# Start of the PEER phase: bank assignment of the first-round gate groups, accumulator start, and the peeled first batch across the tensor, scalar and vector engines

A Trainium2 kernel in raw Bass, reviewed for correctness before it was run.

## The reference

~~~python
import math
import jax, jax.numpy as jnp
from jax import lax
import numpy as np
D_MODEL = 1024
BATCH = 1
SEQ = 512
DEPTH = 2
N_MIXERS = 2
N_CONV = (DEPTH + 1) // 2
N_ATTN = DEPTH // 2
CONV_WIDTH = 31
N_HEADS = 16
HEAD_DIM = D_MODEL // N_HEADS
BLOCK_Q = 128
PEER_HEADS = 8
PEER_DQ = 256
PEER_DQH = PEER_DQ // 2
N_KEYS = 128
N_EXPERTS = N_KEYS * N_KEYS
PEER_TOPK = 16
PEER_CHUNK = 128
ADA_CHUNKS = 6
EPS = 1e-6
kernel_name = 'hybrid_conv_stickbreak_peer_adaln'
def _rmsnorm(x, g):
    x32 = x.astype(jnp.float32)
    y = x32 * lax.rsqrt(jnp.mean(x32 * x32, axis=-1, keepdims=True) + EPS)
    return y.astype(x.dtype) * g
def _layernorm(x, g, b):
    x32 = x.astype(jnp.float32)
    mu = jnp.mean(x32, axis=-1, keepdims=True)
    var = jnp.mean(jnp.square(x32 - mu), axis=-1, keepdims=True)
    y = (x32 - mu) * lax.rsqrt(var + EPS)
    return y.astype(x.dtype) * g + b
def _conformer_conv(h, w_in, b_in, w_dw, b_dw, ln_g, ln_b, w_out, b_out):
    a, gate = jnp.split(h @ w_in + b_in, 2, axis=-1)
    u = a * jax.nn.sigmoid(gate)
    u = lax.conv_general_dilated(
        u, w_dw[:, None, :], window_strides=(1,),
        padding=[(CONV_WIDTH - 1, 0)],
        dimension_numbers=('NWC', 'WIO', 'NWC'),
        feature_group_count=D_MODEL) + b_dw
    u = jax.nn.silu(_layernorm(u, ln_g, ln_b))
    return u @ w_out + b_out
def _stick_breaking_attention(h, w_qkv, w_o):
    B, S, _ = h.shape
    qkv = (h @ w_qkv).reshape(B, S, 3, N_HEADS, HEAD_DIM)
    q = jnp.transpose(qkv[:, :, 0], (0, 2, 1, 3))
    k = jnp.transpose(qkv[:, :, 1], (0, 2, 1, 3))
    v = jnp.transpose(qkv[:, :, 2], (0, 2, 1, 3))
    scale = 1.0 / math.sqrt(HEAD_DIM)
    outs = []
    for blk in range(S // BLOCK_Q):
        q0 = blk * BLOCK_Q
        kend = q0 + BLOCK_Q
        qb = q[:, :, q0:kend]
        kb = k[:, :, :kend]
        vb = v[:, :, :kend]
        z = jnp.einsum('bhqd,bhkd->bhqk', qb, kb).astype(jnp.float32) * scale
        t_idx = q0 + jnp.arange(BLOCK_Q)[:, None]
        s_idx = jnp.arange(kend)[None, :]
        mask = s_idx < t_idx
        log_beta = jax.nn.log_sigmoid(z)
        log_1m = jnp.where(mask, -jax.nn.softplus(z), 0.0)
        log_w = log_beta + lax.cumsum(log_1m, axis=3, reverse=True) - log_1m
        a = jnp.where(mask, jnp.exp(log_w), 0.0).astype(vb.dtype)
        outs.append(jnp.einsum('bhqk,bhkd->bhqd', a, vb))
    o = jnp.concatenate(outs, axis=2)
    o = jnp.transpose(o, (0, 2, 1, 3)).reshape(B, S, N_HEADS * HEAD_DIM)
    return o @ w_o
def _peer(h, w_q, sub_keys, u_tab, v_tab):
    B, S, D = h.shape
    T = B * S
    hf = h.reshape(T, D)
    q = (hf @ w_q).reshape(T, PEER_HEADS, 2, PEER_DQH)
    s = jnp.einsum('thcd,hcnd->thcn', q, sub_keys).astype(jnp.float32)
    top_s, top_i = lax.top_k(s, PEER_TOPK)
    cand = (top_s[:, :, 0, :, None] + top_s[:, :, 1, None, :]).reshape(
        T, PEER_HEADS, PEER_TOPK * PEER_TOPK)
    best_s, best_c = lax.top_k(cand, PEER_TOPK)
    i1 = jnp.take_along_axis(top_i[:, :, 0], best_c // PEER_TOPK, axis=-1)
    i2 = jnp.take_along_axis(top_i[:, :, 1], best_c % PEER_TOPK, axis=-1)
    experts = i1 * N_KEYS + i2
    gates = jax.nn.softmax(best_s, axis=-1).astype(h.dtype)
    n_chunk = T // PEER_CHUNK
    hk = PEER_HEADS * PEER_TOPK
    xs = hf.reshape(n_chunk, PEER_CHUNK, D)
    es = experts.reshape(n_chunk, PEER_CHUNK, hk)
    gs = gates.reshape(n_chunk, PEER_CHUNK, hk)
    def chunk(args):
        xc, ec, gc = args
        u_sel = u_tab[ec]
        act = jax.nn.gelu(jnp.einsum('tkd,td->tk', u_sel, xc), approximate=False) * gc
        return jnp.einsum('tk,tkd->td', act, v_tab[ec])
    y = lax.map(chunk, (xs, es, gs))
    return y.reshape(B, S, D)
def setup_inputs(seed: int = 0) -> dict:
    key = jax.random.key(seed)
    ks = jax.random.split(key, 24)
    D = D_MODEL
    n = jax.random.normal
    f = jnp.float32
    inv = D ** -0.5
    return {
        'x': n(ks[0], (BATCH, SEQ, D), f),
        'c': n(ks[1], (BATCH, D), f),
        'ada_w': n(ks[2], (DEPTH, D, ADA_CHUNKS * D), f) * (0.5 * inv),
        'ada_b': n(ks[3], (DEPTH, ADA_CHUNKS * D), f) * 0.01,
        'norm_mix_g': 1.0 + 0.02 * n(ks[4], (DEPTH, D), f),
        'norm_ffn_g': 1.0 + 0.02 * n(ks[5], (DEPTH, D), f),
        'cv_w_in': n(ks[6], (N_CONV, D, 2 * D), f) * inv,
        'cv_b_in': n(ks[7], (N_CONV, 2 * D), f) * 0.01,
        'cv_w_dw': n(ks[8], (N_CONV, CONV_WIDTH, D), f) * CONV_WIDTH ** -0.5,
        'cv_b_dw': n(ks[9], (N_CONV, D), f) * 0.01,
        'cv_ln_g': 1.0 + 0.02 * n(ks[10], (N_CONV, D), f),
        'cv_ln_b': n(ks[11], (N_CONV, D), f) * 0.01,
        'cv_w_out': n(ks[12], (N_CONV, D, D), f) * inv,
        'cv_b_out': n(ks[13], (N_CONV, D), f) * 0.01,
        'sb_w_qkv': n(ks[14], (N_ATTN, D, 3 * N_HEADS * HEAD_DIM), f) * inv,
        'sb_w_o': n(ks[15], (N_ATTN, N_HEADS * HEAD_DIM, D), f) * (N_HEADS * HEAD_DIM) ** -0.5,
        'pk_w_q': n(ks[16], (DEPTH, D, PEER_HEADS * PEER_DQ), f) * inv,
        'pk_keys': n(ks[17], (DEPTH, PEER_HEADS, 2, N_KEYS, PEER_DQH), f) * PEER_DQH ** -0.5,
        'pk_u': n(ks[18], (DEPTH, N_EXPERTS, D), f) * inv,
        'pk_v': n(ks[19], (DEPTH, N_EXPERTS, D), f),
        'final_g': 1.0 + 0.02 * n(ks[20], (D,), f),
    }
def reference(x, c, ada_w, ada_b, norm_mix_g, norm_ffn_g, cv_w_in, cv_b_in, cv_w_dw,
              cv_b_dw, cv_ln_g, cv_ln_b, cv_w_out, cv_b_out, sb_w_qkv, sb_w_o,
              pk_w_q, pk_keys, pk_u, pk_v, final_g):
    c_act = jax.nn.silu(c)
    for i in range(DEPTH):
        mod = (c_act @ ada_w[i] + ada_b[i])[:, None, :]
        sh1, sc1, g1, sh2, sc2, g2 = jnp.split(mod, ADA_CHUNKS, axis=-1)
        h = _rmsnorm(x, norm_mix_g[i]) * (1.0 + sc1) + sh1
        j = i // N_MIXERS
        if i % N_MIXERS == 0:
            m = _conformer_conv(h, cv_w_in[j], cv_b_in[j], cv_w_dw[j], cv_b_dw[j],
                                cv_ln_g[j], cv_ln_b[j], cv_w_out[j], cv_b_out[j])
        else:
            m = _stick_breaking_attention(h, sb_w_qkv[j], sb_w_o[j])
        x = x + g1 * m
        h = _rmsnorm(x, norm_ffn_g[i]) * (1.0 + sc2) + sh2
        x = x + g2 * _peer(h, pk_w_q[i], pk_keys[i], pk_u[i], pk_v[i])
    return _rmsnorm(x, final_g)
_drawn_inputs = setup_inputs
def setup_inputs(seed=0):
    import zlib
    import numpy as np
    out = dict(_drawn_inputs(seed))
    spreads = {}
    factors = {'norm_mix_g': 2.736,
     'cv_b_in': 4.221,
     'cv_b_dw': 3.205,
     'cv_ln_g': 2.922,
     'cv_ln_b': 4.126,
     'cv_b_out': 3.014,
     'final_g': 2.939}
    for name, (base, spread) in spreads.items():
        noise = np.random.default_rng([zlib.crc32(name.encode()), seed]).standard_normal(out[name].shape)
        drawn = base * np.exp(spread * noise) if base else spread * noise
        out[name] = __import__('jax').numpy.asarray(drawn.astype(out[name].dtype))
    for name, factor in factors.items():
        out[name] = (out[name] * factor).astype(out[name].dtype)
    return out
~~~

## The kernel before

This version passed the check below.

Parts that the change does not touch are left out, as marked.

~~~python
from contextlib import ExitStack, contextmanager
import concourse.bass as bass
from concourse import mybir
F32 = mybir.dt.float32
I32 = mybir.dt.int32
U32 = mybir.dt.uint32
U16 = mybir.dt.uint16
BF16 = mybir.dt.bfloat16
ALU = mybir.AluOpType
ACT = mybir.ActivationFunctionType
AX = mybir.AxisListType
P = 128
D = 1024
SEQ = 512
DEPTH = 2
KB = D // P
TILES = SEQ // P
HALF = 2 * P
WIDTH = 31
HEADS = 16
HD = D // HEADS
PAIRS = HEADS // 2
PH = 8
NK = 128
TOPK = 16
PICKS = PH * TOPK
MANY, FEW = 3, 4
CAND = MANY * TOPK + (TOPK - MANY) * FEW
assert (MANY + 1) * (FEW + 1) > TOPK
EPS = 1e-6
LOWEST = -3.0e38
NC = 256
CHUNK = KB * NC
UR = 8
VR = 4
BATCH = 8
BATCHES = PICKS // BATCH
ROUNDS = 2
ROUND = NK // ROUNDS
GROUP = 8
GROUPS = HALF // GROUP
SPARE = 2
QUAD = 4
PER_BATCH = NK // (2 * BATCHES)
COLS = {}
# ... lines 46 to 50 left out
N_COLS = _at
ADA_CHUNKS = 6 * D // NC
STRIP = 32
STRIPS = P // STRIP
NOW = 8
QKV = [kind * 4 + j for j in range(4) for kind in range(3)]
BEGIN = [8, 0, 4] + QKV[3:]
AMID = (4, 8)
REST = [_i for _i in QKV if _i not in AMID]
FIRST = 6
CHAIN = ([("glu", 0, h, i) for h in range(2) for i in range(8)] +
# ... lines 62 to 66 left out
NUMBER = {_c: _n for _n, _c in enumerate(CHAIN)}
LATE, SPARES = 6, 6
BESIDE = ({("glu", 0, 0, _i): [(0, _n) for _n in range(NOW + max(2 * _i - 2, 0), NOW + max(2 * _i, 1))] for _i in range(1, 8)} |
# ... lines 70 to 72 left out
AHEAD_AT = NUMBER["qkv", 1, 0, BEGIN[0]]
DURING = 96
BEFORE = 2
V_BEHIND = (1, 2, 3, 5, 6, 7)
V_STEP = len(V_BEHIND)
V_UPTO = (0, 1, 3, 4, 6)
assert V_STEP * BATCHES == DURING and DURING % BATCH == 0 and PICKS - DURING == BEFORE * BATCH + HEADS
ADA = [_a for _c in CHAIN for _a in BESIDE.get(_c, ())]
OF_ADA = {_a: _n for _n, _a in enumerate(ADA)}
SH1, SC1, G1, SH2, SC2, G2 = range(0, ADA_CHUNKS, D // NC)
class Steps:
# ... lines 84 to 103 left out
    @contextmanager
    def loop(self, times, per, start=0):
        base, static = self.count, self.static
        with self.engine.Fori(start, start + times) as i:
# ... lines 108 to 112 left out
def build(nc, a, out):
    with ExitStack() as ctx:
        def sb(name, shape, dt=F32):
            return ctx.enter_context(nc.sbuf_tensor(name, shape, dt))
        def ps(name):
            return ctx.enter_context(nc.psum_tensor(name, [P, 512], F32))
        def sem(name):
            return ctx.enter_context(nc.semaphore(name))
# ... lines 121 to 196 left out
        PAST = WIDTH - 1
        LONG = PAST + SEQ
# ... lines 199 to 205 left out
        chosen_of = [r[:, 1024:1536].bitcast(BF16).rearrange("p (k n) -> p k n", k=TOPK) for r in rank_room]
        gates_0 = region[:, SPARE * HALF:].rearrange("p (i t) -> p i t", t=HALF)
        gates_1 = region[:, 0:ROUND * HALF].rearrange("p (q i r) -> p q i r", i=ROUND, r=QUAD)
        out_e = [ps(f"out_e{i}") for i in range(4)]
        acc = [ps("acc0"), ps("acc1")]
        mid = [ps("mid0"), ps("mid1")]
        turned = [acc[0], acc[1], mid[1]]
        UNITS = 2 * HEADS
        AFTER = FIRST
        PROJECTED = ((0, 1), (2,), (3, 4), (5,), (6, 7), (8,), (), ())
        def keys_seen(tt):
            return (2 + tt + 1) * P
        first_banks = [mid, [acc[1], out_e[3]]]
        first_turned = [out_e[2:4], acc]
        turned_picks = [out_e[0][:, 0:HALF], out_e[0][:, HALF:2 * HALF], out_e[1][:, 0:HALF]]
        mean, var = out_e[1][:, 0:HALF], out_e[2][:, 0:HALF]
        mean_part, var_part = out_e[1][:, HALF:2 * HALF], out_e[2][:, HALF:2 * HALF]
        def col(name, i=None, n=1):
            at, size = COLS[name]
            return cols[:, at:at + size] if i is None else cols[:, i + at:i + at + n]
        cols_in, b_out_in, final_in, keys_in = map(sem, ("cols_in", "b_out_in", "final_in", "keys_in"))
        x_in = [sem(f"x_in{h}") for h in range(2)]
        consts_ready = sem("consts_ready")
        weights_in = [sem(f"weights_in{i}") for i in range(2)]
        bias_in = sem("bias_in")
# ... lines 231 to 268 left out
        LAST = (2, 3, 0, 1)
        CREDIT = 2
        U_CREDIT, V_CREDIT = BATCH, BATCH
# ... lines 272 to 279 left out
        BEGUN = norm_no(1, 0, 0, 0) // 2
# ... lines 281 to 283 left out
        xn_next = scratch[:, D:2 * D]
        def normed_rows(h, which, tt):
            return h_rows[:, tt, :] if which and h else xn
        def pair_rows(tt):
            return (xn, xn_next)[tt]
        pair_banks = [mid, out_e[0:2]]
        N_NORMS = 4 * 2 * DEPTH
        PK = {(l, h): half_no(l, h) * 8 for l in range(DEPTH) for h in range(2)}
        quarters = [slice(0, KB // 2), slice(KB // 2, KB)]
        block = ctx.enter_context(nc.Block())
        EIGHTH = 8
        ITERS = GROUPS // EIGHTH
        OWN = GROUPS - ITERS
        def own_no(n):
            return n // EIGHTH * (EIGHTH - 1) + n % EIGHTH
        def group_of(m):
            return m // (EIGHTH - 1) * EIGHTH + m % (EIGHTH - 1)
        def by_pool(n):
            return n % EIGHTH == EIGHTH - 1
        def dense_no(l, g, i=0):
            return (l * ROUNDS + g) * ROUND + i
        @block.sync
        def _(sp):
            sp.dma_start(cols[:, :], a["cols"]).then_inc(cols_in, 16)
            src = {("ada", 0): a["ada0"], ("ada", 1): a["ada1"], ("glu", 0): a["w_in"], ("out", 0): a["w_out"],
                   ("pk", 0): a["pk0"], ("qkv", 1): a["w_qkv"], ("out", 1): a["w_o"], ("pk", 1): a["pk1"]}
            def load(n):
                stage, l, h, i = CHAIN[n]
                if n - AHEAD_AT in (0, 1):
                    sp.wait_ge(vtab_used, l * NK - 1 + n % 2)
                elif n >= 2:
                    sp.wait_ge(acc_full, n - 1)
                else:
                    sp.wait_ge(now_used, n + 1)
                sp.dma_start(weights[:, n % 2, :], src[stage, l][i, :, :]).then_inc(weights_in[n % 2], 16)
            def load_ada(l, i):
                n = OF_ADA[l, i]
                sp.wait_ge(*((ada_used, n - 1) if n >= 2 else (now_used, NOW)))
                sp.dma_start(ada_slots[n % 2], src["ada", l][i, :, :]).then_inc(ada_in[n % 2], 16)
            def load_late():
                for n in range(LATE):
                    if n < 2:
                        sp.wait_ge(acc_full, AHEAD_AT - 1 + (AHEAD_AT + n) % 2)
                    else:
                        sp.wait_ge(late_used, n - 1)
                    sp.dma_start(weights[:, n % 2, :], a["ada1"][ADA_CHUNKS - LATE + n, :, :]).then_inc(late_in[n % 2], 16)
            def tables(l):
                def u_in_(i, s):
                    sp.dma_start(weights[:, s, 0:D], a["u_t"][bass.ds(i + l * NK, 1), :, :].rearrange("a p n -> p (a n)")
                                 ).then_inc(utab_in[s], 16)
                def v_in_(i, s):
                    sp.dma_start(weights[:, s, D:2 * D], a["pk_v"][bass.ds((i + l * NK) * NK, NK), :]).then_inc(vtab_in[s], 16)
                for s in range(2):
                    if l == 0:
# ... lines 338 to 344 left out
                def pair(i, more):
                    for s in range(2):
                        n = i * 2 + s + dense_no(l, 0)
                        if s == 0 or more:
                            sp.wait_ge(e_dots_full, n)
                            u_in_(i * 2 + (s + 1), 1 - s)
                        sp.wait_ge(vtab_used, n - 1)
                        v_in_(i * 2 + s, s)
                if l < DEPTH - 1:
# ... lines 354 to 399 left out
        def _(pool):
# ... lines 401 to 423 left out
            def v_row(q, b, par, r):
                pool.wait_ge(v_used, (b + q * BATCHES) * BATCH + (r + 1 + V_CREDIT - VR))
                steps.apart()
                nc.gpsimd.indirect_dma_start(v_rows[:, r % VR, :], None, a["pk_v"], bass.IndirectOffsetOnAxis(
                    ap=idx_now[:, 1, par, r:r + 1], axis=0)).then_inc(v_in[r % VR], 16)
            def indices(q, b, par, dst):
                pool.wait_ge(*((u_used, (b + q * BATCHES) * BATCH + (1 + U_CREDIT - BATCH)) if dst == 0 else
                               (v_used, (b + q * BATCHES) * BATCH + (1 + V_CREDIT - BATCH))))
                steps.apart()
                stage_indices(q, b, par, dst)
            def uneven(q, t):
                more = t + 1 < BATCHES
                if more:
# ... lines 437 to 445 left out
            def v_batch(q, b, par):
                indices(q, b, par, 1)
                for r in range(BATCH):
                    v_row(q, b, par, r)
            def both(q, b, par, after, between={}):
                indices(q, b, par, 1)
                if after:
# ... lines 453 to 459 left out
            def eighth_hots(l, j):
                n = j * EIGHTH + EIGHTH - 1
                if j:
                    pool.wait_ge(gates_full, l * ROUNDS * GROUPS + CREDIT + n - EIGHTH + 1)
                else:
                    pool.wait_ge(picks_t_ready, l + 1)
                for t in range(GROUP):
                    key_1, key_2, gate = (pick_t[:, m, n * GROUP + t:n * GROUP + t + 1] for m in range(3))
# ... lines 468 to 470 left out
            def number_places(l):
                if l:
                    pool.wait_ge(v_used, 2 * l * PICKS + V_CREDIT)
                nc.gpsimd.iota(iota_places, pattern=[[1, TOPK], [0, 4 * TOPK]], base=0, channel_multiplier=0,
                               allow_small_or_imprecise_dtypes=True).then_inc(iota_ready, 1)
# ... lines 476 to 544 left out
        def _(pe):
# ... lines 546 to 658 left out
            def strips_summed(h, to, full, n):
                pe.wait_ge(part_ready, 2 * h + n + 1)
                nc.tensor.matmul(to, strips[:, 0:1].to_broadcast([P, P]), ln_rstd, start=True, stop=True).then_inc(full, 1)
            def mean_sum(h):
                strips_summed(h, mean, mean_full, 0)
            def variance_sum(h):
                strips_summed(h, var, var_full, 1)
            def conv_out(h, i):
# ... lines 667 to 674 left out
                by_token("out", 0, h, i, lhs, b_out_row)
            def score(l, h, i, bank=None):
                n = i + PK[l, h]
                to = mid[i % 2] if bank is None else bank
# ... lines 679 to 822 left out
                    by_token("out", 1, h, i, lambda k, tt: q_t[:, k, tt * P:(tt + 1) * P])
            def peer(l):
                pe.wait_ge(scores_ready, PK[l, 1] + PH + CREDIT)
                pe.wait_ge(looked_up, PK[l, 0] + PH)
                pe.wait_ge(picks_ready, 4 * l + 2)
                pe.wait_ge(ada_ready, 3)
                pe.wait_ge(h_rows_ready, 2 * l + 2)
                for m in range(3):
                    for tt in range(2):
                        src = pick_key[:, tt, m, :] if m < 2 else pick_gate[:, 0, tt, :]
                        last = nc.tensor.transpose(turned_picks[m][:, tt * P:(tt + 1) * P], src, ident[:, :])
                last.then_inc(picks_t_full, 1)
                def clear(c):
                    nc.tensor.matmul(out_e[c][:, :], zero_row[0:1, :], zero_row[0:1, 0:1].to_broadcast([1, 512]), start=True, stop=False)
                clear(2)
                def first_gates(n):
                    m = own_no(n)
                    if by_pool(n):
                        pe.wait_ge(pool_hots_ready, l * ITERS + n // EIGHTH + 1)
                        ones, twos = pool_hot1, pool_hot2
                    else:
                        pe.wait_ge(hots_ready, l * (OWN + GROUPS) + m + 1)
                        pe.wait_ge(hots_weighed, l * OWN + m + 1)
                        ones, twos = hot1[:, m % 2], hot2[:, m % 2]
                    pe.wait_ge(gates_ready, l * ROUNDS * GROUPS + n + 1)
                    for t in range(GROUP):
                        first = t if t < GROUP // 2 else t - 1
# ... lines 850 to 852 left out
                def gates_group(i, s):
                    n = i * 2 + (l * ROUNDS * GROUPS + s)
                    pe.wait_ge(hots_ready, i * 2 + (l * ROUNDS * GROUPS + s + 1 - (l + 1) * ITERS))
                    pe.wait_ge(gates_ready, n + 1)
                    for t in range(GROUP):
                        last = nc.tensor.matmul(mid[s][:, t * ROUND:(t + 1) * ROUND], hot2[:, s, t, :], hot1[:, s, t, :],
                                                start=True, stop=True)
                    last.then_inc(gates_full, 1)
                def u_block(pair, s):
                    pe.wait_ge(utab_in[s], pair * 16 + (dense_no(l, 0) // 2 + 1) * 16)
                    n = pair * 2 + (dense_no(l, 0) + s)
                    if type(n) is not int or n >= 2:
                        pe.wait_ge(e_gelu_ready, n - 1)
                    for k in range(KB):
                        last = nc.tensor.matmul(acc[s][:, 0:HALF], weights[:, s, k * P:(k + 1) * P], h_t[:, k, :],
                                                start=k == 0, stop=k == KB - 1)
                    last.then_inc(e_dots_full, 1)
                def v_part(pair, s, tt, stop=False):
                    if tt == 0:
                        pe.wait_ge(vtab_in[s], pair * 16 + (dense_no(l, 0) // 2 + 1) * 16)
                        pe.wait_ge(e_act_ready, pair * 2 + (dense_no(l, 0) + s + 1))
                    for c in range(2):
                        last = nc.tensor.matmul(out_e[2 * tt + c][:, :], e_act[:, s, tt * P:(tt + 1) * P],
                                                weights[:, s, D + c * 512:D + (c + 1) * 512], start=False, stop=stop)
                    return last
                def v_block(pair, s):
                    v_part(pair, s, 0)
                    v_part(pair, s, 1).then_inc(vtab_used, 1)
                u_block(0, 0)
                for n in range(GROUPS):
                    first_gates(n)
                pe.wait_ge(picks_t_ready, l + 1)
                for c in range(2):
                    clear(c)
                pe.wait_ge(gates_ready, (l * ROUNDS + 1) * GROUPS + CREDIT)
                clear(3)
                with pe.Fori(0, ROUND // 4) as i:
                    for n in range(2):
                        u_block(i * 2 + n, 1)
                        gates_group(i + GROUPS // 2, n)
                        v_block(i * 2 + n, 0)
                        u_block(i * 2 + (n + 1), 0)
                        v_block(i * 2 + n, 1)
                with pe.Fori((ROUNDS - 1) * ROUND // 2, NK // 2 - 1) as pair:
                    for s in range(2):
                        u_block(pair + s, 1 - s)
                        v_block(pair, s)
                u_block(NK // 2 - 1, 1)
                v_part(NK // 2 - 1, 0, 0)
                v_part(NK // 2 - 1, 1, 0, True).then_inc(v_half, 1)
                v_part(NK // 2 - 1, 0, 1).then_inc(vtab_used, 1)
                v_part(NK // 2 - 1, 1, 1, True).then_inc(vtab_used, 1)
            pe.wait_ge(c_pad_ready, 1)
            for i in range(NOW):
                pe.wait_ge(now_in[i], 16)
                ada_chunk(i, now[i], out_e[0], i == 0).then_inc(now_used, 1)
# ... lines 909 to 956 left out
            for n in range(LATE):
                pe.wait_ge(late_in[n % 2], 16 * (n // 2 + 1))
                ada_chunk(ADA_CHUNKS - LATE + n, weights[:, n % 2, :], out_e[0], False).then_inc(late_used, 1)
            ada_bias_in(2, out_e[0])
            spread_columns(2, acc[1])
# ... lines 962 to 985 left out
        def _(act):
# ... lines 987 to 1022 left out
            def pair_norm(h):
# ... lines 1024 to 1026 left out
                for tt in range(2):
                    take_pair(h, tt)
            def norm(l, h, which, between=None, query=None, scores_of=None):
                act.wait_ge(mod_ready, 3 if l else 1 + which)
                act.wait_ge(rstd_ready, root_no(l, h, which) + 1)
# ... lines 1032 to 1066 left out
            def square_dev(h):
                for n, blocks in enumerate(quarters):
                    act.wait_ge(centred, 2 * h + n + 1)
                    nc.scalar.activation(c_sq[:, blocks, :], c_ts[h][:, blocks, :], ACT.Square).then_inc(squared, 1)
            def deviation(h):
                act.wait_ge(var_full, h + 1)
# ... lines 1073 to 1088 left out
            def first_attention():
# ... lines 1090 to 1106 left out
                def pair_out(pair):
                    act.wait_ge(o_full, pair + 1)
                    nc.scalar.activation(q_t[:, pair, :], mid[pair % 2][:, 0:HALF], ACT.Copy).then_inc(o_ready, 1)
                sigmoids(0)
                for pair in range(PAIRS):
# ... lines 1112 to 1119 left out
            def second_attention():
# ... lines 1121 to 1137 left out
                def pair_out(pair):
                    act.wait_ge(o_full, PAIRS + pair + 1)
                    nc.scalar.activation(q_t[:, pair, :], mid[0][:, 0:HALF], ACT.Copy).then_inc(o_ready, 1)
                act.wait_ge(looked_up, PK[1, 0] + FIRST)
                sigmoids(0)
# ... lines 1143 to 1150 left out
            def take_q(l, h, i):
                act.wait_ge(acc_full, full("pk", l, h, i))
                nc.scalar.activation(qs[:, i % 2, :], acc[NUMBER["pk", l, h, i] % 2][:, :], ACT.Copy).then_inc(acc_free, 1)
            def take_scores(l, h, i, bank=None):
                act.wait_ge(scores_full, PK[l, h] + i + 1)
                nc.scalar.activation(scores[h][:, :, i * (2 * NK):(i + 1) * (2 * NK)],
# ... lines 1157 to 1176 left out
            def exps(l, h):
                for tt in range(2):
                    j = 2 * half_no(l, h) + tt
                    act.wait_ge(best_ready, j + 1)
                    nc.scalar.activation(pick_gate[:, h, tt, :], pick_gate[:, h, tt, :], ACT.Exp).then_inc(exp_ready, 1)
            def row_gelu(q, b):
                act.wait_ge(dots_ready, b + (q * BATCHES + 1))
                at = bass.ds(b * BATCH, BATCH)
                nc.scalar.activation(acts[:, at], dots[:, at], ACT.Gelu).then_inc(gelu_ready, 1)
            def peer(l):
                act.wait_ge(picks_t_full, l + 1)
                nc.scalar.activation(pick_t[:, 2, :], turned_picks[2], ACT.Copy)
                nc.scalar.activation(pick_t[:, 0:2, :].rearrange("p m t -> p (m t)"), out_e[0][:, :], ACT.Copy).then_inc(picks_t_ready, 1)
                exps(l, 1)
                def take_gates(g, i, s):
                    act.wait_ge(gates_full, i * 2 + ((l * ROUNDS + g) * GROUPS + s + 1 + CREDIT))
                    if g == 0:
                        for c, bank in enumerate(first_banks[s]):
                            last = nc.scalar.activation(
                                gates_0[:, :, (2 * i + s) * GROUP + c * (GROUP // 2):(2 * i + s) * GROUP + (c + 1) * (GROUP // 2)],
                                bank[:, :].rearrange("p (t i) -> p i t", i=NK)[:, c * ROUND:(c + 1) * ROUND, :], ACT.Copy)
                        last.then_inc(gates_ready, 1)
                    else:
                        act.wait_ge(e_act_ready, i * 4 + (dense_no(l, 0) + 2 * s + 1))
                        nc.scalar.activation(gates_1[:, bass.ds(i * (2 * SPARE) + s * SPARE, SPARE), :, :],
                                             mid[s][:, :].rearrange("p (q r i) -> p q i r", q=SPARE, r=QUAD), ACT.Copy
                                             ).then_inc(gates_ready, 1)
                def weigh_hots(m):
                    act.wait_ge(hots_marked, l * OWN + m + 1)
                    for t in range(GROUP // 2, GROUP):
                        token = group_of(m) * GROUP + t
                        last = nc.scalar.activation(hot1[:, m % 2, t, :], hot1[:, m % 2, t, :], ACT.Copy,
                                                    scale=pick_t[:, 2, token:token + 1])
                    last.then_inc(hots_weighed, 1)
                act.wait_ge(picks_t_ready, l + 1)
                for m in range(2):
                    weigh_hots(m)
                for n in range(GROUPS):
                    take_gates(0, n // 2, n % 2)
                    if not by_pool(n) and own_no(n) + 2 < OWN:
                        weigh_hots(own_no(n) + 2)
                row_gelu(2 * l, 0)
                for g in range(ROUNDS):
                    q = 2 * l + g
                    def blocks(b):
                        for n in range(PER_BATCH):
                            act.wait_ge(e_dots_full, b * PER_BATCH + (dense_no(l, g) + n + 1))
                            nc.scalar.activation(e_act[:, n % 2, :], acc[n % 2][:, 0:HALF], ACT.Gelu).then_inc(e_gelu_ready, 1)
                            if g == 0 and n % 2:
                                take_gates(1, b, n // 2)
                    if l < DEPTH - 1 or g == 0:
                        with act.Fori(0, BATCHES - 1) as b:
                            blocks(b)
                            row_gelu(q, b + 1)
                    else:
                        with act.Fori(0, BATCHES - 2) as b:
                            blocks(b)
                            row_gelu(q, b + 1)
                        act.wait_ge(x_first, 1)
                        square_last(LAST[0])
                        blocks(BATCHES - 2)
                        row_gelu(q, BATCHES - 1)
                        root_last(LAST[0])
                    blocks(BATCHES - 1)
# ... lines 1241 to 1319 left out
        def _(dve):
# ... lines 1321 to 1325 left out
            def reciprocal_root(l, h, which):
                dve.wait_ge(root_ready, root_no(l, h, which) + 1)
                nc.vector.reciprocal(rstd[:, h, :], root[:, h, :]).then_inc(rstd_ready, 1)
            def begin_root(tt):
                dve.wait_ge(root_ready, BEGUN + tt + 1)
                nc.vector.reciprocal(rstd[:, 0, tt:tt + 1], root[:, 0, tt:tt + 1]).then_inc(rstd_ready, 1)
            def begin_columns():
                n = norm_no(1, 0, 0, 0)
# ... lines 1334 to 1386 left out
            def normalise(h):
                dve.wait_ge(dev_ready, h + 1)
                steps(nc.vector.reciprocal(ln_rstd, ln_rstd))
                for blocks in quarters:
                    tt_op(c_ts[h][:, blocks, :], c_ts[h][:, blocks, :], ln_rstd.unsqueeze(1).to_broadcast(wide), ALU.mult
                          ).then_inc(normed, 1)
            def attention(h, between=None):
                def head_weights(head, par, e):
                    keys = [(2 * h + tt + 1) * P for tt in range(2)]
# ... lines 1396 to 1408 left out
                    for tt, n in enumerate(keys):
                        if tt:
                            steps.settle()
                        tt_op(beta[:, e, tt, 0:n - 1], beta[:, e, tt, 0:n - 1], stay[:, e, tt, 1:n], ALU.mult).then_inc(a_ready, 1)
                with steps.loop(PAIRS // 2, 8 if h else 24) as i:
                    for par in range(2):
# ... lines 1415 to 1427 left out
            def choose(h, number):
# ... lines 1429 to 1432 left out
                steps.behind(tt_op(chosen_of[h], place_i[:, :, :, :].rearrange("p t c i -> p (t c i)").unsqueeze(1)
                                   .to_broadcast([P, TOPK, 4 * TOPK]), iota_places, ALU.is_equal))
            def rank(l, h, head, between=None, marked=False):
                mark = None if marked or not head else 0 if head == PH - 1 else 1
                number = PK[l, h] + head
# ... lines 1438 to 1449 left out
                def sums_of(rows, n, at):
                    both_sums = rank_room[h][:, 2 * NK:4 * NK].rearrange("p (t n) -> p t n", t=2)[:, :, at:at + len(rows) * n]
                    steps.behind(tt_op(both_sums.rearrange("p t (i k) -> p t i k", k=n),
                                       top[:, :, 0, rows[0]:rows[-1] + 1].unsqueeze(3).to_broadcast([P, 2, len(rows), n]),
                                       top[:, :, 1, 0:n].unsqueeze(2).to_broadcast([P, 2, len(rows), n]), ALU.add))
                dve.wait_ge(scores_ready, number + 1 + CREDIT)
                for c in range(2):
                    both_apart(lambda tt: max_(top[:, tt, c, 0:8], list_(tt, c)))
# ... lines 1458 to 1495 left out
            def less_best(l, h):
                mark_places(l, h, PH - 1)
                for tt in range(2):
                    gates = pick_gate[:, h, tt, :].rearrange("p (h k) -> p h k", h=PH)
                    steps(nc.vector.tensor_copy(gate_max[:, h, tt, :].unsqueeze(2), gates[:, :, 0:1]))
                    tt_op(gates, gates, gate_max[:, h, tt, :].unsqueeze(2).to_broadcast([P, PH, TOPK]), ALU.subtract
                          ).then_inc(best_ready, 1)
            def softmax(l, h):
                for tt in range(2):
                    gates = pick_gate[:, h, tt, :].rearrange("p (h k) -> p h k", h=PH)
# ... lines 1506 to 1508 left out
                    tt_op(gates, gates, gate_inv[:, h, tt, :].unsqueeze(2).to_broadcast([P, PH, TOPK]), ALU.mult
                          ).then_inc(picks_ready, 1)
            def u_dot(q, b, r):
                dve.wait_ge(u_in[r], (b + q * BATCHES) * 16 + 16)
                stt_op(out=u_rows[:, r, :], in0=u_rows[:, r, :], scalar=1.0, in1=h_rows[:, q % 2, :], op0=ALU.mult, op1=ALU.mult,
                       accum_out=dots[:, bass.ds(b * BATCH + r, 1)]).then_inc(u_used, 1)
            def dots_done(q, b):
                dve.wait_ge(u_used, (b + q * BATCHES) * BATCH + (BATCH + U_CREDIT))
                dve.sem_inc(dots_ready, 1)
            def weigh(q, b):
                dve.wait_ge(gelu_ready, b + (q * BATCHES + 1))
                at = bass.ds(b * BATCH, BATCH)
                tt_op(acts[:, at], acts[:, at], pick_gate[:, 1, q % 2, at], ALU.mult).then_inc(acts_ready, 1)
                dve.wait_ge(acts_ready, b + (q * BATCHES + 1))
            def v_add(q, b, r):
                n = (b + q * BATCHES) * BATCH + r
                dve.wait_ge(v_in[r % VR], (b + q * BATCHES) * (16 * BATCH // VR) + 16 * (r // VR + 1))
                dve.wait_ge(v_used, n + V_CREDIT)
                y = y_of[q % 2]
                stt_op(out=y, in0=v_rows[:, r % VR, :], scalar=acts[:, bass.ds(b * BATCH + r, 1)], in1=y,
                       op0=ALU.mult, op1=ALU.add).then_inc(v_used, 1)
            def add_gather(g, c):
                half = slice(c * 512, (c + 1) * 512)
                steps(tt_op(y_tmp[:, :], y_of[g][:, half], g2_row[:, half], ALU.mult))
                steps(tt_op(x[:, 2 + g, half], x[:, 2 + g, half], y_tmp[:, :], ALU.add))
            def peer(l):
                dve.wait_ge(picks_t_ready, l + 1)
                def hots(i, s):
                    dve.wait_ge(gates_full, i * 2 + ((l * ROUNDS + 1) * GROUPS + s + 1))
                    tokens = bass.ds(i * (2 * GROUP) + s * GROUP, GROUP)
                    wide = [P, GROUP, ROUND]
                    full = [P, GROUP, NK]
# ... lines 1541 to 1546 left out
                def first_hots(m):
                    n, s = group_of(m), m % 2
                    dve.wait_ge(gates_full, l * ROUNDS * GROUPS + (n + 1 if m < 2 else group_of(m - 2) + 1 + CREDIT))
                    tokens = slice(n * GROUP, (n + 1) * GROUP)
                    own = slice(n * GROUP, n * GROUP + GROUP // 2)
                    wide, full, half = [P, GROUP, ROUND], [P, GROUP, NK], [P, GROUP // 2, ROUND]
                    tt_op(hot1[:, s, :, :], iota_keys[:, 0:ROUND].unsqueeze(1).to_broadcast(wide),
                          turned_picks[0][:, tokens].unsqueeze(2).to_broadcast(wide), ALU.is_equal).then_inc(hots_marked, 1)
                    tt_op(hot2[:, s, :, :], iota_keys[:, :].unsqueeze(1).to_broadcast(full),
                          turned_picks[1][:, tokens].unsqueeze(2).to_broadcast(full), ALU.is_equal)
                    dve.wait_ge(hots_marked, l * OWN + m + 1)
                    mine = hot1[:, s, 0:GROUP // 2, :]
                    tt_op(mine, mine, turned_picks[2][:, own].unsqueeze(2).to_broadcast(half), ALU.mult).then_inc(hots_ready, 1)
                dve.wait_ge(h_rows_ready, 2 * l + 2)
                for j in range(BATCH):
                    for m in range(j * OWN // BATCH, (j + 1) * OWN // BATCH):
                        first_hots(m)
                    if j == 0:
                        softmax(l, 1)
                    u_dot(2 * l, 0, j)
                dots_done(2 * l, 0)
                for g in range(ROUNDS):
                    q = 2 * l + g
                    if g:
                        dve.wait_ge(gates_ready, (l * ROUNDS + g + 1) * GROUPS + CREDIT)
                    steps(nc.vector.memset(y_of[g], 0.0))
                    if not g:
                        dve.wait_ge(gates_ready, (l * ROUNDS + g + 1) * GROUPS + CREDIT)
                    def four(b, after, between=None, uneven=False):
                        if not uneven:
                            weigh(q, b)
                        for n in range(PER_BATCH):
                            e_now = e_act[:, n % 2, :]
                            if g == 0:
                                gate = region[:, bass.ds(b * (PER_BATCH * HALF) + (SPARE + n) * HALF, HALF)]
                            else:
                                gate = gates_1[:, :, bass.ds(b * PER_BATCH + n, 1), :]
                                e_now = e_now.rearrange("p (q r) -> p q r", r=QUAD).unsqueeze(2)
                            dve.wait_ge(e_gelu_ready, b * PER_BATCH + (dense_no(l, g) + n + 1))
                            tt_op(e_now, e_now, gate, ALU.mult).then_inc(e_act_ready, 1)
                            if g == 0 and n % 2 == 0:
                                hots(b, n // 2)
                            if between and n == 1:
                                between()
                            for r in range(n * BATCH // PER_BATCH, (n + 1) * BATCH // PER_BATCH):
                                if after:
                                    u_dot(*after, r)
                                if not uneven:
                                    v_add(q, b, r)
                            if uneven:
                                for k in range(b * V_STEP + V_UPTO[n], b * V_STEP + V_UPTO[n + 1]):
                                    if k % BATCH == 0:
                                        weigh(q, k // BATCH)
                                    v_add(q, k // BATCH, k % BATCH)
                        if after:
                            dots_done(*after)
                    if (l, g) == (0, 1):
                        for b in range(BATCHES):
                            four(b, (q, b + 1) if b + 1 < BATCHES else None, None, True)
                        return
                    with steps.loop(BATCHES - 1, PER_BATCH if g == 0 else 0) as b:
                        four(b, (q, b + 1))
                    def first_scaled():
                        dve.wait_ge(final_in, 16)
                        scale_last(0, LAST[0])
                    four(BATCHES - 1, (q + 1, 0) if g == 0 else None, first_scaled if g and l == DEPTH - 1 else None)
                    dve.wait_ge(v_used, (q + 1) * PICKS + V_CREDIT)
                    dve.wait_ge(gates_full, (l + 1) * ROUNDS * GROUPS + CREDIT)
                    for c in range(2):
                        add_gather(g, c)
                    if l == DEPTH - 1 and not g:
                        dve.sem_inc(x_first, 1)
                dve.sem_inc(x_gather, 1)
            def scale_last(n, t):
                dve.wait_ge(last_root_ready, n + 1)
                steps(nc.vector.reciprocal(rstd[:, t // 2, t % 2:t % 2 + 1], root[:, t // 2, t % 2:t % 2 + 1]))
                stt_op(out=x[:, t, :], in0=x[:, t, :], scalar=rstd[:, t // 2, t % 2:t % 2 + 1], in1=final_row, op0=ALU.mult,
                       op1=ALU.mult).then_inc(out_ready, 1)
            def add_dense(l, tt):
                dve.wait_ge(*((vtab_used, (l + 1) * NK) if tt else (v_half, l + 1)))
                for c in range(2):
                    steps.behind(tt_op(y_tmps[:, c, :], out_e[2 * tt + c][:, :], g2_row[:, c * 512:(c + 1) * 512], ALU.mult))
# ... lines 1629 to 1633 left out
            def late_row(at, n):
                dve.wait_ge(v_in[n % VR], (at + PICKS) * (16 // VR) + 16 * (n // VR + 1))
                dve.wait_ge(v_used, at + (PICKS + n + V_CREDIT))
                stt_op(out=y_of[1], in0=v_rows[:, n % VR, :], scalar=acts[:, bass.ds(at + n, 1)], in1=y_of[1],
                       op0=ALU.mult, op1=ALU.add).then_inc(v_used, 1)
            def late_gather():
                dve.wait_ge(v_used, 2 * PICKS + V_CREDIT)
                for c in range(2):
                    add_gather(1, c)
                dve.sem_inc(x_gather, 1)
            dve.wait_ge(c_silu_ready, 1)
            steps(nc.vector.memset(c_pad[:, :, :], 0.0))
            nc.vector.tensor_copy(c_pad[:, :, STRIP - 1:STRIP], c_act[:, :].unsqueeze(2)).then_inc(c_pad_ready, 1)
            nc.vector.tensor_reduce(strips[:, :], ident[:, :].rearrange("p (j m) -> p m j", j=STRIPS), axis=AX.X, op=ALU.add
                                    ).then_inc(strips_ready, 1)
# ... lines 1649 to 1740 left out
def kernel(**inputs):
# ... lines 1742 to 1768 left out
    for name, array in arrays.items():
        array = np.ascontiguousarray(array)
        feeds[f"in_{name}"] = array
        aps[name] = nc.dram_tensor(f"in_{name}", array.shape, mybir.dt.from_np(array.dtype), kind="ExternalInput").ap()
    out = nc.dram_tensor("out", (SEQ, D), F32, kind="ExternalOutput").ap()
# ... lines 1774 to 1777 left out
~~~

## The change

The change shortens the hand-over from the first-round gate groups to the dense expert loop. The two PSUM bank pairs of the gate groups are exchanged so that `acc[1]` frees one group earlier and the second u block can start sooner. The zeroing matmuls and one memset go away because the first v block uses `start=True` and the first row add is a plain multiply. The first batch is peeled on all three engines so that the first `hots`, the dense gelu and the softmax can be reordered.

~~~diff
--- before.py
+++ after.py
@@ -214,9 +214,9 @@
         AFTER = FIRST
         PROJECTED = ((0, 1), (2,), (3, 4), (5,), (6, 7), (8,), (), ())
         def keys_seen(tt):
             return (2 + tt + 1) * P
-        first_banks = [mid, [acc[1], out_e[3]]]
+        first_banks = [[acc[1], out_e[3]], mid]
         first_turned = [out_e[2:4], acc]
         turned_picks = [out_e[0][:, 0:HALF], out_e[0][:, HALF:2 * HALF], out_e[1][:, 0:HALF]]
         mean, var = out_e[1][:, 0:HALF], out_e[2][:, 0:HALF]
         mean_part, var_part = out_e[1][:, HALF:2 * HALF], out_e[2][:, HALF:2 * HALF]
@@ -292,8 +292,9 @@
         quarters = [slice(0, KB // 2), slice(KB // 2, KB)]
         block = ctx.enter_context(nc.Block())
         EIGHTH = 8
         ITERS = GROUPS // EIGHTH
+        EARLY = 5
         OWN = GROUPS - ITERS
         def own_no(n):
             return n // EIGHTH * (EIGHTH - 1) + n % EIGHTH
         def group_of(m):
@@ -831,11 +832,8 @@
                     for tt in range(2):
                         src = pick_key[:, tt, m, :] if m < 2 else pick_gate[:, 0, tt, :]
                         last = nc.tensor.transpose(turned_picks[m][:, tt * P:(tt + 1) * P], src, ident[:, :])
                 last.then_inc(picks_t_full, 1)
-                def clear(c):
-                    nc.tensor.matmul(out_e[c][:, :], zero_row[0:1, :], zero_row[0:1, 0:1].to_broadcast([1, 512]), start=True, stop=False)
-                clear(2)
                 def first_gates(n):
                     m = own_no(n)
                     if by_pool(n):
                         pe.wait_ge(pool_hots_ready, l * ITERS + n // EIGHTH + 1)
@@ -866,34 +864,36 @@
                     for k in range(KB):
                         last = nc.tensor.matmul(acc[s][:, 0:HALF], weights[:, s, k * P:(k + 1) * P], h_t[:, k, :],
                                                 start=k == 0, stop=k == KB - 1)
                     last.then_inc(e_dots_full, 1)
-                def v_part(pair, s, tt, stop=False):
+                def v_part(pair, s, tt, stop=False, start=False):
                     if tt == 0:
                         pe.wait_ge(vtab_in[s], pair * 16 + (dense_no(l, 0) // 2 + 1) * 16)
                         pe.wait_ge(e_act_ready, pair * 2 + (dense_no(l, 0) + s + 1))
                     for c in range(2):
                         last = nc.tensor.matmul(out_e[2 * tt + c][:, :], e_act[:, s, tt * P:(tt + 1) * P],
-                                                weights[:, s, D + c * 512:D + (c + 1) * 512], start=False, stop=stop)
+                                                weights[:, s, D + c * 512:D + (c + 1) * 512], start=start, stop=stop)
                     return last
-                def v_block(pair, s):
-                    v_part(pair, s, 0)
-                    v_part(pair, s, 1).then_inc(vtab_used, 1)
+                def v_block(pair, s, start=False):
+                    v_part(pair, s, 0, start=start)
+                    v_part(pair, s, 1, start=start).then_inc(vtab_used, 1)
                 u_block(0, 0)
                 for n in range(GROUPS):
                     first_gates(n)
-                pe.wait_ge(picks_t_ready, l + 1)
-                for c in range(2):
-                    clear(c)
-                pe.wait_ge(gates_ready, (l * ROUNDS + 1) * GROUPS + CREDIT)
-                clear(3)
-                with pe.Fori(0, ROUND // 4) as i:
+                pe.wait_ge(gates_ready, (l * ROUNDS + 1) * GROUPS - 1 + CREDIT)
+                def four(i, first=False):
                     for n in range(2):
                         u_block(i * 2 + n, 1)
                         gates_group(i + GROUPS // 2, n)
-                        v_block(i * 2 + n, 0)
+                        if first and n == 0:
+                            pe.wait_ge(picks_t_ready, l + 1)
+                            pe.wait_ge(gates_ready, (l * ROUNDS + 1) * GROUPS + CREDIT)
+                        v_block(i * 2 + n, 0, first and n == 0)
                         u_block(i * 2 + (n + 1), 0)
                         v_block(i * 2 + n, 1)
+                four(0, True)
+                with pe.Fori(1, ROUND // 4) as i:
+                    four(i)
                 with pe.Fori((ROUNDS - 1) * ROUND // 2, NK // 2 - 1) as pair:
                     for s in range(2):
                         u_block(pair + s, 1 - s)
                         v_block(pair, s)
@@ -1214,19 +1214,23 @@
                 for n in range(GROUPS):
                     take_gates(0, n // 2, n % 2)
                     if not by_pool(n) and own_no(n) + 2 < OWN:
                         weigh_hots(own_no(n) + 2)
-                row_gelu(2 * l, 0)
                 for g in range(ROUNDS):
                     q = 2 * l + g
-                    def blocks(b):
+                    def blocks(b, first=False):
                         for n in range(PER_BATCH):
                             act.wait_ge(e_dots_full, b * PER_BATCH + (dense_no(l, g) + n + 1))
                             nc.scalar.activation(e_act[:, n % 2, :], acc[n % 2][:, 0:HALF], ACT.Gelu).then_inc(e_gelu_ready, 1)
+                            if first and n == 0:
+                                row_gelu(q, 0)
                             if g == 0 and n % 2:
                                 take_gates(1, b, n // 2)
+                    if g == 0:
+                        blocks(0, True)
+                        row_gelu(q, 1)
                     if l < DEPTH - 1 or g == 0:
-                        with act.Fori(0, BATCHES - 1) as b:
+                        with act.Fori(int(g == 0), BATCHES - 1) as b:
                             blocks(b)
                             row_gelu(q, b + 1)
                     else:
                         with act.Fori(0, BATCHES - 2) as b:
@@ -1519,13 +1523,16 @@
                 dve.wait_ge(gelu_ready, b + (q * BATCHES + 1))
                 at = bass.ds(b * BATCH, BATCH)
                 tt_op(acts[:, at], acts[:, at], pick_gate[:, 1, q % 2, at], ALU.mult).then_inc(acts_ready, 1)
                 dve.wait_ge(acts_ready, b + (q * BATCHES + 1))
-            def v_add(q, b, r):
+            def v_add(q, b, r, first=False):
                 n = (b + q * BATCHES) * BATCH + r
                 dve.wait_ge(v_in[r % VR], (b + q * BATCHES) * (16 * BATCH // VR) + 16 * (r // VR + 1))
                 dve.wait_ge(v_used, n + V_CREDIT)
                 y = y_of[q % 2]
+                if first:
+                    ts_op(y, v_rows[:, r % VR, :], acts[:, bass.ds(b * BATCH + r, 1)], None, ALU.mult).then_inc(v_used, 1)
+                    return
                 stt_op(out=y, in0=v_rows[:, r % VR, :], scalar=acts[:, bass.ds(b * BATCH + r, 1)], in1=y,
                        op0=ALU.mult, op1=ALU.add).then_inc(v_used, 1)
             def add_gather(g, c):
                 half = slice(c * 512, (c + 1) * 512)
@@ -1560,22 +1567,25 @@
                 dve.wait_ge(h_rows_ready, 2 * l + 2)
                 for j in range(BATCH):
                     for m in range(j * OWN // BATCH, (j + 1) * OWN // BATCH):
                         first_hots(m)
-                    if j == 0:
-                        softmax(l, 1)
+                    if j < EARLY:
+                        u_dot(2 * l, 0, j)
+                for j in range(EARLY, BATCH - 1):
                     u_dot(2 * l, 0, j)
+                hots(0, 0)
+                u_dot(2 * l, 0, BATCH - 1)
+                softmax(l, 1)
                 dots_done(2 * l, 0)
                 for g in range(ROUNDS):
                     q = 2 * l + g
                     if g:
                         dve.wait_ge(gates_ready, (l * ROUNDS + g + 1) * GROUPS + CREDIT)
-                    steps(nc.vector.memset(y_of[g], 0.0))
-                    if not g:
+                    if g:
+                        steps(nc.vector.memset(y_of[g], 0.0))
+                    else:
                         dve.wait_ge(gates_ready, (l * ROUNDS + g + 1) * GROUPS + CREDIT)
-                    def four(b, after, between=None, uneven=False):
-                        if not uneven:
-                            weigh(q, b)
+                    def four(b, after, between=None, uneven=False, first=False):
                         for n in range(PER_BATCH):
                             e_now = e_act[:, n % 2, :]
                             if g == 0:
                                 gate = region[:, bass.ds(b * (PER_BATCH * HALF) + (SPARE + n) * HALF, HALF)]
@@ -1583,17 +1593,19 @@
                                 gate = gates_1[:, :, bass.ds(b * PER_BATCH + n, 1), :]
                                 e_now = e_now.rearrange("p (q r) -> p q r", r=QUAD).unsqueeze(2)
                             dve.wait_ge(e_gelu_ready, b * PER_BATCH + (dense_no(l, g) + n + 1))
                             tt_op(e_now, e_now, gate, ALU.mult).then_inc(e_act_ready, 1)
-                            if g == 0 and n % 2 == 0:
+                            if n == 0 and not uneven:
+                                weigh(q, b)
+                            if g == 0 and n % 2 == 0 and not (first and n == 0):
                                 hots(b, n // 2)
                             if between and n == 1:
                                 between()
                             for r in range(n * BATCH // PER_BATCH, (n + 1) * BATCH // PER_BATCH):
                                 if after:
                                     u_dot(*after, r)
                                 if not uneven:
-                                    v_add(q, b, r)
+                                    v_add(q, b, r, first and r == 0)
                             if uneven:
                                 for k in range(b * V_STEP + V_UPTO[n], b * V_STEP + V_UPTO[n + 1]):
                                     if k % BATCH == 0:
                                         weigh(q, k // BATCH)
@@ -1603,9 +1615,11 @@
                     if (l, g) == (0, 1):
                         for b in range(BATCHES):
                             four(b, (q, b + 1) if b + 1 < BATCHES else None, None, True)
                         return
-                    with steps.loop(BATCHES - 1, PER_BATCH if g == 0 else 0) as b:
+                    if g == 0:
+                        four(0, (q, 1), first=True)
+                    with steps.loop(BATCHES - 1 - (g == 0), PER_BATCH if g == 0 else 0, int(g == 0)) as b:
                         four(b, (q, b + 1))
                     def first_scaled():
                         dve.wait_ge(final_in, 16)
                         scale_last(0, LAST[0])
~~~

## The check

The check is the build for the chip, then a run in the instruction-level simulator with its race detector on. The run must end, and the outputs must be finite and agree with the reference within bounds. The ways it can end:

A. it passes
B. a data race: two accesses to the same memory (SBUF, PSUM or DRAM) that nothing orders, a PSUM bank conflict among them
C. a semaphore race: a wait that different increments can meet, or an increment or clear that is not ordered with a wait and can change what the wait sees
D. deadlock or hang: instructions wait on each other for ever, whether the build finds the cycle, the simulator stops, or the run times out
E. NaN or inf turns up in an output or on the way
F. wrong values: finite, but they differ from the reference by more than the check allows
G. a read of memory that was never written or still holds another tile's data, or an access out of bounds
H. the build refuses the kernel: no space, an operand or instruction that the hardware rules do not allow, or a check of the builder such as low-precision accumulation
I. the chip stops the program with an error

## The review, before the run

Constants: GROUPS = 32, OWN = 28, ITERS = 4, PER_BATCH = 4, BATCHES = 16. `gates_ready` and `gates_full` both carry CREDIT = 2.

**`mid` at the round change (least trusted).**
- `take_gates(0, n // 2, n % 2)` reads `first_banks[n % 2]`. With the pairs exchanged, group 30 is in `acc[1]`/`out_e[3]` and group 31 is in `mid[0]`/`mid[1]`.
- PE waits `(l * ROUNDS + 1) * GROUPS - 1 + CREDIT`. For l = 0 that is 33, so 31 groups are taken (0 to 30). This is right for `u_block(0, 1)` into `acc[1]`.
- `gates_group(16, 0)` then has n = 32 and waits `gates_ready >= n + 1`, again 33. It writes `mid[0]`, while group 31's take, the 34th count, is what reads `mid[0]`.
- The wait for 34 stands after `gates_group`, in front of `v_block`. In the old code group 31 was in `acc[1]`/`out_e[3]`, and PE waited for 34 before the whole loop.

Other paths that could order that write after ACT's read:
- `hots_ready >= 29` comes from `hots(0, 0)`, which now runs before DVE's `gates_ready` wait. It waits `gates_full >= 33`, meaning groups 0 to 30 are full. That says nothing about ACT's take of group 31.
- `u_block(0, 1)` has n = 1 and no `e_gelu_ready` wait for l = 0. For l = 1 it waits for 128, which is all layer 0.
- `utab_in[1]` is a table load with no visible tie to that take.

No visible line closes this. ACT's read of `mid[0]` for group 31 and PE's next write of it are unordered, in one bank and the same partitions. In time ACT probably finishes first, so values would likely survive. An ordering-based detector should still report it. The `mid[1]` write, n = 33, waits for 34 and is safe.

**`acc[1]`, `out_e[3]`.** Group 30 is taken at 33, so both are free for `u_block` and `v_block`.

**`out_e` without clears.** The first `v_block` covers all four full banks with `start=True`, and later ones accumulate. `turned_picks` are read by `first_hots` and ACT. `e_act_ready` and `picks_t_ready` order both before the overwrite. Safe.

**`hots(0, 0)` moved early.** Slot 0 was last used by m = 26, group 29. The wait covers groups up to 30. It is the 29th `hots_ready`, as PE expects. `four(0)` skips it once, so the count stays 60 per layer. Safe.

**`steps` counts.** The loop now runs batches 1 to 14 with 4 steps each. The peeled batch adds static steps. The helper already took `start`; its omitted body is presumed right.

**Softmax moved behind the last `u_dot`.** The `u_used` wait no longer covers it. The first `weigh` reads `pick_gate[:, 1, 0]`, written in the tt = 0 pass. The tt = 1 pass presumably settles that write through its own stepped instructions in the omitted lines. Its own slice is read only in round 1. Probably safe.

**ACT and DVE cycle.** ACT does its gelu for block 0, then `row_gelu(q, 0)`. DVE has incremented `dots_ready` before waiting `e_gelu_ready`, and `weigh` follows. `row_gelu(q, 1)` waits for `dots_done` at the end of `four(0)`, whose four gelus are already issued. No cycle.

**Pool.** Dots 5 to 7 come later than before. They need groups up to 30 full, never group 31. Pool's omitted interleaving leaves a small hang risk.

**First row add.** `ts_op` multiplies by `acts` and replaces memset plus add. It still waits on `v_in` and increments `v_used` once. The alias is defined in omitted lines, a small build risk. Round 1 keeps its memset.

**Peeled trip counts.** PE runs `four(0)` plus 15 trips, DVE and ACT one plus 14 plus the last batch. `e_dots_full`, `e_act_ready` and `vtab_used` totals are unchanged.

**Numerics.** Dropping a zero start changes nothing material.

Chances: A 0.12, B 0.75, C 0.02, D 0.04, E 0.01, F 0.02, G 0.01, H 0.02, I 0.01.

Forecast: B

## The result

The version failed with a data race.

~~~text
PsumBankConflict: PSUM bank conflict (core 0): PE WRITE(mid0) and the earlier Activation READ(mid0) both use PSUM bank 6, partitions 0-31, and nothing orders them: the earlier instruction is Activation instruction #359 and engine PE is only synchronized with Activation instructions through #358. Two engines may not access one 2048-byte PSUM bank within the same 32-partition quadrant at the same time, reads included and whether or not their bytes overlap (here partitions 0-127 on Activation and 0-127 on PE): the bank is one single-ported RAM per partition and the hardware does not arbitrate. On trn2 the NEFF runs to completion and NRT reports TRAINIUM_NC_ERROR_TYPE_PSUM_COLLISION (NRT_EXEC_COMPLETED_WITH_ERR, code 1004), a colliding read can return corrupted data and a colliding Activation or DVE write is mostly dropped; measured for every pairing of a PE write, an Activation read or write and a DVE read or write in one block, clean across quadrants and across banks. Order the two with a semaphore wait, or put them on different banks. (neuron-cc's scheduler fences such pairs, in a pass concourse does not run; Tile serializes the accesses to each PSUM bank.)
Prior Instruction I-9472 : ACT Activation wait:S[gates_full]>=34 out=[dt.float32@region_set+760:[[16896, 128], [256, 64], [1, 4]]] in=[dt.float32@mid0_set:[[512, 128], [1, 64], [128, 4]], 0, 1, 0] func=ActivationFunctionType.Copy 
Current Instruction I-6400 :  PE Matmult wait:S[gates_ready]>=33 out=[dt.float32@mid0_set:[[512, 128], [1, 64]]] in=[dt.float32@scratch_set+2048:[[3072, 128], [1, 64]], dt.float32@scratch_set:[[3072, 128], [1, 128]]] start_tensor_calc=True stop_tensor_calc=True tile_size=(128, 128) tile_position=(0, 0) 
~~~

## The repair

A later version passed the same check. Against the failing version:

~~~diff
--- before.py
+++ after.py
@@ -877,22 +877,22 @@
                     v_part(pair, s, 0, start=start)
                     v_part(pair, s, 1, start=start).then_inc(vtab_used, 1)
                 u_block(0, 0)
                 for n in range(GROUPS):
                     first_gates(n)
                 pe.wait_ge(gates_ready, (l * ROUNDS + 1) * GROUPS - 1 + CREDIT)
                 def four(i, first=False):
                     for n in range(2):
                         u_block(i * 2 + n, 1)
-                        gates_group(i + GROUPS // 2, n)
                         if first and n == 0:
                             pe.wait_ge(picks_t_ready, l + 1)
                             pe.wait_ge(gates_ready, (l * ROUNDS + 1) * GROUPS + CREDIT)
+                        gates_group(i + GROUPS // 2, n)
                         v_block(i * 2 + n, 0, first and n == 0)
                         u_block(i * 2 + (n + 1), 0)
                         v_block(i * 2 + n, 1)
                 four(0, True)
                 with pe.Fori(1, ROUND // 4) as i:
                     four(i)
                 with pe.Fori((ROUNDS - 1) * ROUND // 2, NK // 2 - 1) as pair:
                     for s in range(2):
                         u_block(pair + s, 1 - s)
~~~

## Which parts matter

Each of these was run through the same check:

- only the part of the repair at lines 886 to 886 (from `gates_group(i + GROUPS // 2, n)`) of the failing version: deadlocked ("DeadlockException: Deadlock detected! / simulate(): machine quiescent with 26 timeline(s) still parked — deadlock: /   core 0 I-1035: parked on SemWait { wait: SyncWait { sync_type: semaphore, id: 189, ant_name: Some("v_used"), wait_mode: sem_ge_imm, wait_value: Some(13), wait_reg: None }, receive_overhead_ns: 8 }")
- only the part of the repair at lines 890 to 890 (from `v_block(i * 2 + n, 0, first and n == 0)`) of the failing version: failed with a data race, as before

## Why

**The lines that cause it.** Three edits meet at the seam between the two gate rounds:
- `first_banks = [[acc[1], out_e[3]], mid]` puts the odd groups in `mid`, so group 31, the last of the first round, now lies in `mid[0]` and `mid[1]`.
- PE's wait in front of the dense part is lowered to `(l * ROUNDS + 1) * GROUPS - 1 + CREDIT`. The full wait now stands after `gates_group(i + GROUPS // 2, n)`.
- `hots(0, 0)` is moved in front of DVE's own `gates_ready` wait.

**The two accesses in the message, for layer 0.**
- The Activation instruction waits for `gates_full` 34. In `take_gates(0, i, s)` that value is `i * 2 + s + 1 + CREDIT`, so i = 15 and s = 1, which is group 31. The output offset agrees: 760 = SPARE * HALF (512) + 31 * GROUP (248). This is the first of its two reads, from `mid[0]`.
- The PE matmul waits for `gates_ready` 33 and writes 64 columns at the start of `mid0`. That is `gates_group(16, 0)`: n = 32, and the wait is `n + 1`.

`gates_ready` starts from a credit of 2, so 33 means 31 takes, groups 0 to 30. Group 31's take supplies count 34. The message says the same: PE knows of Activation through #358 and the read is #359.

**Why the formula used to fit.** `n + 1` guarantees that group n - 2 has been taken. Before the change, group 30 was the last in `mid`, so 33 was enough for group 32. The exchange makes group 31 the last in `mid`, so the first second-round group needs 34. `gates_group(16, 1)` waits 34 and fits.

The old code also had two further orderings: PE's wait for 34 before the loop, and `hots(0, 0)` behind DVE's wait for 34. The moved `hots(0, 0)` waits only for `gates_full` 33, so `hots_ready` 29 says nothing of group 31's take. The arithmetic is the same for layer 1, but the run stopped before it.

**The repair.** It moves one call, `gates_group(i + GROUPS // 2, n)`, below the two waits. The one that matters is `pe.wait_ge(gates_ready, (l * ROUNDS + 1) * GROUPS + CREDIT)`. Its count 34 comes from `last.then_inc(gates_ready, 1)` on group 31's second read, and ACT runs in order, so both reads are over. That is a real ordering, not a silenced check. `u_block(0, 1)` still starts at 33, so that part of the overlap remains. The `picks_t_ready` wait guards the overwrite of `out_e` and has nothing to do with this fault.

**The partial runs** are the two ends of that one move.
- With only the added line, the old unguarded call stays in place, and the race appears as before.
- With only the removal, nothing fills second-round gates. In ACT's code `take_gates(1, 0, 0)` stands after the second gelu and before the third, and it waits for `gates_full` 35. The increment that would meet it, in `gates_group`, is gone from PE's code.
- In DVE's code the wait for the third gelu stands before row add r = 4. DVE therefore waits for ACT, with four adds done and `v_used` at 8 + 4 = 12. In Pool's code `v_row` for batch 1, r = 0 waits for 13, so it waits for DVE.
- The printed 13 fits that `v_row`, though the message does not name the engine. This run shows a missing increment and does not bear on the ordering.

**Not settled.** Whether the two accesses overlapped in simulated time is not shown. Restoring the old `first_banks` order, or raising the wait inside `gates_group`, was not run.

## On a chip

It could do harm on a chip: the PSUM page of the Trainium skill says a PE write and a ScalarE read in the same bank and quadrant at one time are not arbitrated, end in a collision error (status 1004), and mostly give the reader wrong data. By the code, a PE write landing before the read would also replace group 31's gates in `mid[0]` with group 32's. Whether the accesses meet depends on when PE gets past `u_block(0, 1)` and the `hots_ready` wait, against group 31's take, and nothing shown measures that.

## The review in hindsight

The review named the fault and the letter. The deciding step was to carry the exchanged banks to the last group of the round and compare it with the first group of the next: "`gates_group(16, 0)` then has n = 32 and waits `gates_ready >= n + 1`, again 33. It writes `mid[0]`, while group 31's take, the 34th count, is what reads `mid[0]`."

It then looked for any other path that might order the pair. It traced `hots_ready >= 29` back to the moved `hots(0, 0)`, and that to `gates_full >= 33`, which covers groups 0 to 30 only. It also checked `e_gelu_ready` and `utab_in[1]` before calling the place open. PE's wait value in the tool message, `gates_ready` 33, is the one it worked out. ACT's 34 in the message is a wait on `gates_full`, which the review did not compute; the review's 34 is the `gates_ready` count that the same take supplies.

Its remark that the values "would likely survive" is a guess about timing that the run does not settle, and the forecast did not lean on it. No real flaw shows in the deciding argument.

## What to carry to other kernels

When a change exchanges or renames the banks of a double buffer, work out the first reuse after the seam between two phases. With a starting credit of two and one increment per item in order, a wait for count n + 1 shows that the items up to n - 2 have been taken and says nothing of item n - 1, so check that item n - 1 does not still read the bank. When a wait is lowered or moved later to gain overlap, list every write that now stands in front of it, and check that the semaphore value each one still waits for covers the last reader of its bank. If another engine's work is hoisted in the same change, check that no ordering passed through the wait it was hoisted over.
